# A change to a kernel

A Trainium2 kernel in Tile for eight cores. Each change is traced through the code before it is run; then its result is given, and at the end why.

## The inputs

From the reference program:

~~~python
D_MODEL = 1024
BATCH = 1
SEQ = 1024
DEPTH = 1
GRID_W = 64
CTX_LEN = 256
RET_HEADS = 4
RET_DV = D_MODEL // (2 * RET_HEADS)
RET_DK = RET_DV // 2
HG_HEADS = 4
HG_DV = D_MODEL // (2 * HG_HEADS)
HG_DK = HG_DV
RET_QK_W = RET_HEADS * RET_DK
RET_V_W = RET_HEADS * RET_DV
HG_K_W = HG_HEADS * HG_DK
HG_V_W = HG_HEADS * HG_DV
PROJ_WIDTHS = (RET_QK_W, RET_QK_W, RET_V_W, RET_V_W, HG_K_W, HG_K_W, HG_K_W, HG_V_W, HG_V_W)
PROJ_W = sum(PROJ_WIDTHS)
CHUNK = 64
ROPE_BASE = 10000.0
EPS = 1e-6
N_EXPERTS = 32
TOP_K = 4
D_FF = D_MODEL
SWIGLU_LIMIT = 7.0
SWIGLU_ALPHA = 1.702
MOE_BLOCK = 128
kernel_name = "hybrid_retention_hgrn2_moe_dit"
_drawn_inputs = setup_float32
def setup_float32(seed: int = 0) -> dict:
    key = jax.random.key(0)
    ks = jax.random.split(key, 20)
    f32 = jnp.float32
    sd = D_MODEL ** -0.5
    nrm = lambda k, s: jax.random.normal(k, s, f32)
    return {
        "x": nrm(ks[0], (BATCH, SEQ, D_MODEL)),
        "c": nrm(ks[1], (BATCH, D_MODEL)),
        "ctx": nrm(ks[2], (BATCH, CTX_LEN, D_MODEL)),
        "c_ctx": nrm(ks[3], (D_MODEL,)),
        "w_ada": nrm(ks[4], (DEPTH, D_MODEL, 6 * D_MODEL)) * sd,
        "b_ada": nrm(ks[5], (DEPTH, 6 * D_MODEL)) * 0.02,
        "norm_mix_w": 1.0 + 0.02 * nrm(ks[6], (DEPTH, D_MODEL)),
        "norm_ffn_w": 1.0 + 0.02 * nrm(ks[7], (DEPTH, D_MODEL)),
        "w_in": nrm(ks[8], (DEPTH, D_MODEL, PROJ_W)) * sd,
        "w_out": nrm(ks[9], (DEPTH, D_MODEL, D_MODEL)) * sd,
        "hg_lb": nrm(ks[10], (DEPTH + 1, 2, HG_K_W)) * 0.5,
        "hg_norm_w": 1.0 + 0.02 * nrm(ks[11], (DEPTH, HG_DV)),
        "router_w": nrm(ks[12], (DEPTH, D_MODEL, N_EXPERTS)) * sd,
        "router_b": nrm(ks[13], (DEPTH, N_EXPERTS)) * 0.01,
        "w1": nrm(ks[14], (DEPTH, N_EXPERTS, D_MODEL, 2 * D_FF)) * sd,
        "b1": nrm(ks[15], (DEPTH, N_EXPERTS, 2 * D_FF)) * 0.02,
        "w2": nrm(ks[16], (DEPTH, N_EXPERTS, D_FF, D_MODEL)) * (D_FF ** -0.5),
        "b2": nrm(ks[17], (DEPTH, N_EXPERTS, D_MODEL)) * 0.02,
        "norm_final_w": 1.0 + 0.02 * nrm(ks[18], (D_MODEL,)),
    }
def setup_float32(seed=0):
    import zlib
    import numpy as np
    out = dict(_drawn_inputs(seed))
    spreads = {}
    factors = {'hg_lb': 2.714,
     'hg_norm_w': 2.982,
     'router_b': 2.855,
     'b1': 6.587,
     'b2': 8.0,
     'norm_final_w': 2.874}
    for name, (base, spread) in spreads.items():
        noise = np.random.default_rng([zlib.crc32(name.encode()), seed]).standard_normal(out[name].shape)
        drawn = base * np.exp(spread * noise) if base else spread * noise
        out[name] = jnp.asarray(drawn.astype(out[name].dtype))
    for name, factor in factors.items():
        out[name] = (out[name] * factor).astype(out[name].dtype)
    return out
def setup_inputs():
    return {k: jnp.asarray(v).astype(jnp.bfloat16) for k, v in setup_float32(0).items()}
~~~

## The kernel

This version passes the check below. Parts that the changes do not touch are left out, as marked.

~~~python
import contextlib
import numpy as np
import ml_dtypes
import concourse.bass as bass
import concourse.tile as tile
from concourse import mybir
from concourse.kernels.custom_comms.mesh import (
    tile_mesh_allgather_device,
    tile_mesh_alltoall_device,
    tile_mesh_reducescatter_device,
)
BF = mybir.dt.bfloat16
F32 = mybir.dt.float32
I32 = mybir.dt.int32
U16 = mybir.dt.uint16
U32 = mybir.dt.uint32
ACT = mybir.ActivationFunctionType
OP = mybir.AluOpType
AX = mybir.AxisListType
GROUPS = [list(range(8))]
DEBUG = False
P = 128
D = 1024
CAP = 256
BIG = 8192.0
EPS = 1e-6
LB_FLOOR = 4.54e-5
def input_shard_spec():
    return {
        "w_ada": (None, None, ("core_a", "core_b", "hbm")),
        "b_ada": (None, ("core_a", "core_b", "hbm")),
        "w1": (None, None, None, None),
    }
def _tables():
    bf = ml_dtypes.bfloat16
    ident = np.eye(P, dtype=np.float32)
    anti = ident[::-1].copy()
    ia = np.stack([ident, anti]).astype(bf)
    n_freq = 16
    inv = 10000.0 ** (-np.arange(n_freq, dtype=np.float64) / n_freq)
    t = np.arange(1024)
    row, col = t // 64, t % 64
    ang = np.concatenate([row[:, None] * inv, col[:, None] * inv], axis=-1)
    cos, sin = np.cos(ang).T, np.sin(ang).T
    cosT = np.concatenate([cos, cos, cos, cos], 0)
    sinT = np.concatenate([-sin, sin, -sin, sin], 0)
    rope = np.zeros((2, P, 2, 1024), np.float32)
    for d in range(2):
        rope[d, :, 0] = cosT[:, ::-1] if d else cosT
        rope[d, :, 1] = sinT[:, ::-1] if d else sinT
    perm = np.zeros((P, P), np.float32)
    for m in range(P):
        perm[(m // 64) * 64 + (m % 64 + 32) % 64, m] = 1.0
    ksel = np.zeros((P, P), np.float32)
    for i in range(64):
        ksel[64 + i, i] = 1.0
    dec = np.zeros((8, P, 256), np.float32)
    cols = np.zeros((8, P, 8), np.float32)
    for pid in range(8):
        hd, dr = pid // 2, pid % 2
        lg = np.log1p(-(2.0 ** ((-6.0 if dr else -5.0) - 2.0 * hd)))
        s = np.arange(P)[:, None]
        tt = np.arange(P)[None, :]
        dec[pid, :, :P] = np.where(tt >= s, np.exp(lg * (tt - s)), 0.0) * 64 ** -0.5
        dec[pid, :, P:] = np.exp(lg * (np.arange(P) + 1))[None, :]
        cols[pid, :, 0] = np.exp(lg * (127 - np.arange(P))) * 64 ** -0.5
        cols[pid, :, 1] = np.exp(lg * (255 - np.arange(P))) * 64 ** -0.5
        cols[pid, :, 2] = np.exp(lg * 128)
        for j in range(4):
            cols[pid, :, 3 + j] = 4 * pid + j
        cols[pid, :, 7] = pid
    lt = np.triu(np.ones((P, P), np.float32), 1)
    consts = np.concatenate(
        [ident, anti, perm, ksel, lt, np.ones((P, P), np.float32),
         np.tile(np.arange(CAP, dtype=np.float32), (P, 1))], axis=1).astype(bf)
    causal = np.tile(np.triu(np.ones((P, P), np.uint16))[:, None, :], (1, 4, 1))
# ... lines 77 to 89 left out
def kernel(tc, ins, outs):
    nc = tc.nc
    pid = nc.partition_id()
    dr = pid % 2
    hd = pid // 2
    T = {k: nc.inline_tensor(v, name="tab_" + k) for k, v in _tables().items()}
    w1, w2 = ins["w1"], ins["w2"]
    part = nc.dram_tensor("moe_part", [1024 + P, D], BF)
    vall_d = nc.dram_tensor("v_all", [1024 + P, D], BF)
    ada_d = nc.dram_tensor("ada_all", [2, 8, 768], F32)
    ada_rows = ada_d[:, :, :].rearrange("w r f -> w (r f)")
    def dbg(name, ap, dt=F32):
        if DEBUG:
            shp = list(ap.shape)
            t = nc.dram_tensor("dbg_" + name, shp, dt)
            nc.sync.dma_start(out=t[tuple(slice(None) for _ in shp)], in_=ap)
    with (
        tc.sbuf_pool(name="keep", bufs=1) as keep,
        tc.sbuf_pool(name="wring", bufs=1) as wring,
        tc.psum_pool(name="psum", bufs=8) as psum,
        contextlib.ExitStack() as stack,
    ):
        def ps32(shape=None):
            return psum.tile([P, 512], F32, tag="ps", name="ps")
        def ps16():
            return psum.tile([P, 1024], BF, tag="ps", name="psb")
        cst = keep.tile([P, 6 * P + CAP], BF, name="cst")
        ident, anti, perm, ksel, ltri, ones = (cst[:, i * P:(i + 1) * P] for i in range(6))
        iota = cst[:, 6 * P:6 * P + CAP]
        cols = keep.tile([P, 8], F32, name="cols")
        meta = keep.tile([P, 64], F32, name="meta")
        trow = keep.tile([P, 8, 2], BF, name="trow")
        SYNC = mybir.DependencyInfo(mybir.DependencyClass.Sync, mybir.DependencyReason.DATA)
        pieces = []
        def w_dma(dst, src, after=None):
            r = nc.sync.dma_start(out=dst, in_=src)
            prev = after if after is not None else (pieces[-2] if len(pieces) > 1 else None)
            if prev is not None:
                tc.add_manual_dep(r.ins, prev.ins.name, SYNC, reason="paced weight stream")
            pieces.append(r)
        def load_w1(e, pool, after=None):
            a = pool.tile([P, 8, 2048], BF, tag="w1", name="w1t", bufs=2 if pool is wring else 1)
            src = w1[0, bass.ds(e, 1)].rearrange("o (k p) f -> p (o k) f", p=P)
            for q in range(4):
                w_dma(a[:, 2 * q:2 * q + 2], src[:, 2 * q:2 * q + 2], after if q == 0 else None)
            return a
        def load_w2(e, pool):
            b = pool.tile([P, 8, 1024], BF, tag="w2", name="w2t")
            src = w2[0, bass.ds(e, 1)].rearrange("o (k p) f -> p (o k) f", p=P)
            for q in range(2):
                w_dma(b[:, 4 * q:4 * q + 4], src[:, 4 * q:4 * q + 4])
            return b
        zero = keep.tile([P, 512], BF, name="zero")
        nc.scalar.preload_act_table_set("natural_log_exp_and_others")
        nc.gpsimd.memset(zero[:], 0.0)
        late_ctx = contextlib.ExitStack()
        stack.enter_context(late_ctx)
        with tc.sbuf_pool(name="mix", bufs=1) as mix, contextlib.ExitStack() as ctx:
            recv = mix.tile([P, 8, 384], BF, name="recv")
# ... lines 149 to 152 left out
            ct = pa.tile([P, 2, 8], BF, name="ct")
            nc.sync.dma_start(out=ct[:, 0, :], in_=ins["c"][0, :].rearrange("(p k) -> p k", p=P))
            nc.sync.dma_start(out=ct[:, 1, :], in_=ins["c_ctx"][:].rearrange("(p k) -> p k", p=P))
            wada = pa.tile([P, 8, 1280], BF, name="wada", tag="wu")[:, :, 0:768]
            wsrc = ins["w_ada"][0].rearrange("(p k) n -> p k n", p=P)
            for i in range(2):
                nc.sync.dma_start(out=wada[:, 4 * i:4 * i + 4], in_=wsrc[:, 4 * i:4 * i + 4])
            bada = pa.tile([2, 768], BF, name="bada")
            for i in range(2):
                nc.scalar.dma_start(out=bada[i:i + 1, :], in_=ins["b_ada"][:, :])
            ia = pa.tile([P, P], BF, name="ia")
            nc.scalar.dma_start(out=ia[:], in_=T["ia"][bass.ds(dr, 1)].rearrange("o p c -> (o p) c"))
            xs = []
            for i in range(10):
                xt = px.tile([P, D], BF, name=f"xt{i}")
                if i < 2:
                    src = ins["ctx"][0, bass.ds(i * P + dr * ((1 - 2 * i) * P), P), :]
                else:
                    j = i - 2
                    src = ins["x"][0, bass.ds(j * P + dr * ((7 - 2 * j) * P), P), :]
                nc.sync.dma_start(out=xt[:], in_=src)
                xs.append(xt)
            nc.gpsimd.dma_start(out=cst[:], in_=T["consts"][:, :])
            wt = pa.tile([P, 8, 768], BF, name="wt")
# ... lines 177 to 179 left out
            for o, n, off in wcols:
                nc.sync.dma_start(
                    out=wt[:, :, o:o + n],
                    in_=ins["w_in"][0, :, bass.ds(off, n)].rearrange("(k p) n -> p k n", p=P))
            nw = pa.tile([P, 8], BF, name="nw")
            hlb = pa.tile([P, 2], BF, name="hlb")
            hgn = mix.tile([P, 1], BF, name="hgn")
            with nc.allow_non_contiguous_dma(reason="column layout of a vector"):
                nc.gpsimd.dma_start(out=nw[:], in_=ins["norm_mix_w"][0, :].rearrange("(k p) -> p k", p=P))
                for i in range(2):
                    nc.gpsimd.dma_start(
                        out=hlb[:, i:i + 1],
                        in_=ins["hg_lb"][i, bass.ds(dr, 1), bass.ds(hd * 128, 128)].rearrange("o p -> p o"))
                nc.gpsimd.dma_start(out=hgn[:], in_=ins["hg_norm_w"][:, :].rearrange("o p -> p o"))
            nc.gpsimd.dma_start(out=cols[:], in_=T["cols"][bass.ds(pid, 1)].rearrange("o p c -> (o p) c"))
            rope = base.tile([P, 2, 1024], BF, name="rope")
            dec = base.tile([P, 256], BF, name="dec")
            causal = base.tile([P, 4, P], U16, name="causal")
            ce = pa.tile([P, 16], F32, name="ce")
# ... lines 199 to 202 left out
            cs = pa.tile([P, 2, 8], BF, name="cs")
            nc.vector.tensor_tensor(cs[:].rearrange("p a k -> p (a k)"), ce[:], ctf, OP.mult)
            mine = pa.tile([P, 768], F32, name="mine", tag="mine")[0:2, :]
# ... lines 206 to 210 left out
            for j in range(2):
                nc.vector.tensor_tensor(mine[:, j * 384:(j + 1) * 384], pts[j][:2, :384],
                                        bada[:, j * 384:(j + 1) * 384], OP.add)
            tile_mesh_allgather_device(tc, ada_d[:, :, :], mine, "R p f -> S p R f", replica_groups=GROUPS)
            a16 = pa.tile([16, 2, P], F32, name="a16")
            for w in range(2):
                nc.gpsimd.dma_start(out=a16[:, w, :], in_=ada_rows[w, 0:2 * D].rearrange("(a p) -> a p", p=P))
            idf = pa.tile([16, 16], F32, name="idf")
            nc.gpsimd.tensor_copy(idf[:], ident[:16, :16])
            pt = ps32()
            for w in range(2):
                nc.tensor.transpose(pt[:, w * 16:(w + 1) * 16], a16[:, w, :], idf[:])
            pv = pt[:, 0:32].rearrange("p (w a) -> p a w", w=2)
            sh1 = pa.tile([P, 8, 2], F32, name="sh1")
            a1 = pa.tile([P, 8, 2], F32, name="a1")
            got_ada = nc.vector.tensor_copy(sh1[:], pv[:, 0:8, :])
            nc.vector.tensor_scalar(a1[:], pv[:, 8:16, :], 1.0, None, OP.add)
            nc.vector.tensor_tensor(a1[:], a1[:], nw[:].unsqueeze(2).to_broadcast([P, 8, 2]), OP.mult)
            nc.sync.dma_start(out=rope[:], in_=T["rope"][bass.ds(dr, 1)].rearrange("o p a t -> (o p) a t"))
            nc.sync.dma_start(out=dec[:], in_=T["dec"][bass.ds(pid, 1)].rearrange("o p c -> (o p) c"))
            nc.sync.dma_start(out=causal[:], in_=T["causal"][:, :, :])
            nc.sync.dma_start(out=meta[:], in_=T["meta"][:, :])
            nc.sync.dma_start(out=trow[:], in_=T["trow"][:, :, :])
            wt1 = [load_w1(4 * pid, wring, after=got_ada)]
            wt2 = [load_w2(4 * pid, wring)]
            wt1.append(load_w1(4 * pid + 1, wring))
            for c in range(2):
                nc.sync.dma_start(out=part[:, c * 512:(c + 1) * 512].rearrange("(a p) f -> p a f", p=P),
                                  in_=zero[:].unsqueeze(1).to_broadcast([P, 9, 512]))
                nc.sync.dma_start(out=vall_d[1024:1024 + P, c * 512:(c + 1) * 512], in_=zero[:])
            lbc = base.tile([P, 4], F32, name="lbc")
            nc.vector.tensor_tensor(lbc[:, 0:1], hlb[:, 1:2], hlb[:, 0:1], OP.subtract)
# ... lines 243 to 248 left out
            ss = pa.tile([P, 10], F32, name="ss")
            rs = pa.tile([P, 10], F32, name="rs")
            epsc = keep.tile([P, 1], F32, name="epsc")
            nc.vector.memset(epsc[:], EPS)
            uT = pa.tile([P, 8, 1280], BF, name="uT", tag="wu")
# ... lines 254 to 256 left out
            for gi, (c0, nch) in enumerate(groups):
# ... lines 258 to 262 left out
                for c in range(c0, c0 + nch):
                    jr = px.tile([P, P], BF, name=f"jr{c}")
# ... lines 265 to 282 left out
            qk = base.tile([P, 1280], BF, name="qk")
            hq = base.tile([P, 1024], BF, name="hq")
            sig = base.tile([P, 1280], F32, name="sig")
            slot = [i + dr * (7 - 2 * i) for i in range(8)]
            def sigmoid(dst, src):
                nc.scalar.activation(out=dst, in_=src, func=ACT.Exp, scale=-1.0)
                nc.scalar.activation(out=dst, in_=dst, func=ACT.Ln, bias=1.0)
                nc.scalar.activation(out=dst, in_=dst, func=ACT.Exp, scale=-1.0)
            def project(o, gi):
# ... lines 292 to 299 left out
                elif o == 1:
                    sq = pa.tile([P, 768], F32, name="sq", tag="mine")
# ... lines 302 to 305 left out
            def project_tok(c):
                pt = ps32()
                nn = 384 if c > 1 else 256
                for k in range(8):
                    nc.tensor.matmul(pt[:, :nn], uT[:, k, c * P:(c + 1) * P], wt[:, k, 384:384 + nn],
                                     start=k == 0, stop=k == 7)
                nc.vector.tensor_copy(vt[:, c, :], pt[:, :256])
                if c > 1:
                    sg = pa.tile([P, P], F32, name="sg", tag="sg", bufs=1)
                    sigmoid(sg[:], pt[:, 256:384])
                    nc.vector.tensor_tensor(send[:, bass.ds(slot[c - 2], 1), 256:384].rearrange("p o f -> p (o f)"),
                                            pt[:, 256:384], sg[:], OP.mult)
# ... lines 318 to 327 left out
            kk = p2.tile([P, 1280], BF, name="kk")
# ... lines 329 to 331 left out
            b = p2.tile([P, 1280], F32, name="b")
            nc.vector.tensor_tensor_scan(b[:], ones[:, 0:1].to_broadcast([P, 1280]), la[:], 0.0, OP.mult, OP.add)
            vt = p2.tile([P, 10, 256], BF, name="vt")
            send = p2.tile([P, 8, 384], BF, name="send")
# ... lines 336 to 339 left out
            def etile():
                return p2.tile([P, 1024], F32, name="et", tag="et", bufs=2)
            def xtile():
                return p2.tile([P, 1024], BF, name="xe", tag="xe", bufs=2)
            qh = p2.tile([P, 1024], BF, name="qh")
            kh = p2.tile([P, 1280], BF, name="kh")
            nb = p2.tile([P, 8], F32, name="nb")
            dcy = p2.tile([P, 8], F32, name="dcy")
# ... lines 348 to 362 left out
            khT = p2.tile([P, 10, P], BF, name="khT")
            lev = {}
            for li, m in enumerate((64, 32, 16)):
                e = etile()
                v4 = lambda a: a.rearrange("p (g two m) -> p g two m", two=2, m=m)
                G = 512 // m
# ... lines 369 to 373 left out
                tm = p2.tile([P, 1024], BF, name=f"lev{m}")
# ... lines 375 to 382 left out
            q0 = p2.tile([P, 1024], BF, name="q0")
            k0 = p2.tile([P, 1024], BF, name="k0")
# ... lines 385 to 394 left out
            for c in range(10):
                dstp = pt if c < 8 else pt2
                nc.tensor.transpose(dstp[:, (c % 8) * P:(c % 8 + 1) * P], kh[:, c * P:(c + 1) * P], ident)
            nc.scalar.copy(khT[:, 0:8, :].rearrange("p c f -> p (c f)"), pt[:])
            nc.vector.tensor_copy(khT[:, 8:10, :].rearrange("p c f -> p (c f)"), pt2[:, 0:256])
            qkr = p2.tile([P, 1280], BF, name="qkr")
            for i in range(2):
                pt = ps32()
                nc.tensor.matmul(pt[:], perm, qk[:, 256 + i * 512:768 + i * 512], start=True, stop=True)
                rt = p2.tile([P, 512], BF, name="rt", tag="rt", bufs=1)
                rt2 = p2.tile([P, 512], BF, name="rt2", tag="rt2", bufs=1)
# ... lines 406 to 410 left out
            krT = p2.tile([64, 1024], BF, name="krT")
            qdT = p2.tile([64, 1024], BF, name="qdT")
# ... lines 413 to 416 left out
            nc.gpsimd.tensor_tensor(qdT[:].rearrange("p (c t) -> p c t", c=8),
                                    qkr[:64, 256:1280].rearrange("p (c t) -> p c t", c=8),
                                    dec[:64, P:2 * P].unsqueeze(1).to_broadcast([64, 8, P]), OP.mult)
            ktok = p2.tile([P, 10, 64], BF, name="ktok")
            pt = ps16()
            pt2 = ps16()
            for c in range(10):
                dstp = pt if c < 8 else pt2
                nc.tensor.transpose(dstp[:, (c % 8) * P:(c % 8 + 1) * P], qkr[:, c * P:(c + 1) * P], ident)
            v3 = pt[:].rearrange("p (c f) -> p c f", c=8)
            v32 = pt2[:].rearrange("p (c f) -> p c f", c=8)
# ... lines 428 to 432 left out
            hlat = late.tile([P, D], F32, name="hlat")
            g2r = late.tile([P, D], F32, name="g2r")
            gT = late.tile([32, 8, P], F32, name="gT", tag="gT")
            xn = late.tile([P, 2, D], BF, name="xn", tag="xn")
            xo, nff = xn[:, 0, :], xn[:, 1, :]
            nc.sync.dma_start(out=xo, in_=ins["x"][0, bass.ds(pid * P, P), :])
            nc.sync.dma_start(out=nff, in_=ins["norm_ffn_w"][0:1, :].partition_broadcast(P))
            rw = late.tile([P, 8, 32], BF, name="rw")
            nc.sync.dma_start(out=rw[:], in_=ins["router_w"][0].rearrange("(k p) e -> p k e", p=P))
            rb = late.tile([P, 32], BF, name="rb")
            nc.sync.dma_start(out=rb[:], in_=ins["router_b"][0:1, :].partition_broadcast(P))
            def row(t, v):
                nc.sync.dma_start(out=t[:], in_=ada_rows[0:1, v * D:(v + 1) * D].partition_broadcast(P))
            g1r = late.tile([P, D], F32, name="g1r", tag="r0")
            sh2r = late.tile([P, D], F32, name="sh2r", tag="r1")
            a2r = late.tile([P, D], F32, name="a2r", tag="r2")
# ... lines 449 to 454 left out
            rhs = late.tile([P, 5, 8, 6], BF, name="rhs")
# ... lines 456 to 459 left out
            idf32 = late.tile([P, P], F32, name="idf32")
            nc.gpsimd.tensor_copy(idf32[:], ident)
            on32 = late.tile([P, 32], F32, name="on32")
            nc.gpsimd.memset(on32[:], 1.0)
            br = late.tile([64, P], BF, name="br")
            nc.sync.dma_start(out=br[:], in_=ins["b1"][0, bass.ds(4 * pid, 4), :].rearrange("o (a p) -> (o a) p", p=P))
            bc4 = late.tile([P, 4, 16], F32, name="bc4")
            NL = CAP // P
            pr = p2.tile([P, 8, P], BF, name="pr")
            ph = p2.tile([P, 8, P], BF, name="ph")
            nc.gpsimd.memset(ph[:], 0.0)
            for i in range(2):
                pt = ps32()
                for c in range(4):
                    cc = (4 * i + c) * P
                    nc.tensor.matmul(pt[:, c * P:(c + 1) * P], k0[:, cc:cc + P], q0[:, cc:cc + P],
                                     start=True, stop=True)
                for m in (16, 32, 64):
                    for c in range(4):
                        cc = (4 * i + c) * P
                        for g in range(64 // m):
                            o = 2 * m * g
                            nc.tensor.matmul(pt[o:o + m, c * P + o + m:c * P + o + 2 * m],
                                             lev[m][:, cc + o:cc + o + m], lev[m][:, cc + o + m:cc + o + 2 * m],
                                             start=True, stop=True, skip_group_check=True)
                nc.vector.copy_predicated(ph[:, 4 * i:4 * i + 4, :], causal[:], pt[:].rearrange("p (c t) -> p c t", c=4))
                pt = ps32()
                for c in range(4):
                    cc = (4 * i + c) * P
                    nc.tensor.matmul(pt[:, c * P:(c + 1) * P], krT[:, cc:cc + P], qkr[:64, 256 + cc:256 + cc + P],
                                     start=True, stop=True)
                nc.vector.tensor_tensor(pr[:, 4 * i:4 * i + 4, :], pt[:].rearrange("p (c t) -> p c t", c=4),
                                        dec[:, 0:P].unsqueeze(1).to_broadcast([P, 4, P]), OP.mult)
            sr = p2.tile([64, P], F32, name="sr")
            sh = p2.tile([P, P], F32, name="sh")
# ... lines 495 to 502 left out
            for c in range(8):
                srb = p2.tile([64, P], BF, name="srb", tag="srb", bufs=2)
                shb = p2.tile([P, P], BF, name="shb", tag="shb", bufs=2)
# ... lines 506 to 521 left out
            dbg("send", send[:], BF)
            tile_mesh_alltoall_device(tc, recv[:], send[:], "R p S f -> S p R f", replica_groups=GROUPS)
            ctx.close()
            wring2 = late_ctx.enter_context(tc.sbuf_pool(name="wring2", bufs=1, side="right", reuse_waits="tile"))
            with tc.sbuf_pool(name="pb", bufs=1, reuse_waits="tile") as pb:
                wout = pb.tile([P, 8, D], BF, name="wout")
                nc.sync.dma_start(out=wout[:], in_=ins["w_out"][0].rearrange("(k p) n -> p k n", p=P))
                pt = ps16()
                nc.tensor.transpose(pt[:, 0:64], br[:], ident[:64, :64])
                nc.vector.tensor_copy(bc4[:].rearrange("p e a -> p (e a)"), pt[:, 0:64])
                nc.vector.tensor_scalar(bc4[:, :, 8:16], bc4[:, :, 8:16], 1.0, None, OP.add)
                ss8 = pb.tile([P, 8], F32, name="ss8")
                pos_ = []
                got_recv = None
                for i in range(2):
                    po = ps32()
                    r_ = nc.tensor.matmul(po[:], ident, recv[:, 4 * i:4 * i + 4:2, 0:256], start=True, stop=False)
                    got_recv = got_recv or r_
                    nc.tensor.matmul(po[:], anti, recv[:, 4 * i + 1:4 * i + 4:2, 0:256], start=False, stop=True)
                    sq = pb.tile([P, 512], F32, name="sq", tag="sqb", bufs=1)
# ... lines 542 to 548 left out
                m1 = pb.tile([P, 2, 4, P], F32, name="m1", tag="m1")
                for i in range(2):
                    nc.vector.tensor_tensor(
                        m1[:, :, 2 * i:2 * i + 2, :].rearrange("p y h f -> p h y f"),
                        pos_[i][:].rearrange("p (h y f) -> p h y f", h=2, y=2),
                        ss8[:, 4 * i:4 * i + 4].rearrange("p (h y) -> p h y", y=2).unsqueeze(3).to_broadcast([P, 2, 2, P]), OP.mult)
                m = pb.tile([P, 2, 4, P], BF, name="m", tag="mv")
                nc.vector.tensor_tensor(m[:, 0], m1[:, 0], recv[:, 0:8:2, 256:384], OP.mult)
# ... lines 557 to 559 left out
                for k in range(8):
                    nc.tensor.transpose(pt[:, k * P:(k + 1) * P], mf[:, k, :], ident)
                mT = pb.tile([P, 8, P], BF, name="mT", tag="mT")
                nc.scalar.copy(mT[:, 0:4, :].rearrange("p k t -> p (k t)"), pt[:, 0:512])
                nc.vector.tensor_scalar(mT[:, 4:8, :].rearrange("p k t -> p (k t)"), pt[:, 512:1024], hgn[:], None, OP.mult)
                wt2.append(load_w2(4 * pid + 1, wring2))
                tc.add_manual_dep(pieces[-2].ins, got_recv.ins.name, SYNC, reason="behind the exchange")
                wt1.append(load_w1(4 * pid + 2, wring2))
                hs2 = pb.tile([P, 2], F32, name="hs2")
                for j in range(2):
                    js = slice(j * 512, (j + 1) * 512)
                    py = ps32()
                    for k in range(8):
                        nc.tensor.matmul(py[:], mT[:, k, :], wout[:, k, js], start=k == 0, stop=k == 7)
                    nc.vector.tensor_tensor(hlat[:, js], py[:], g1r[:, js], OP.mult)
                    nc.vector.tensor_tensor(hlat[:, js], hlat[:, js], xo[:, js], OP.add)
                    jk = ps32()
                    nc.scalar.activation(out=jk[:, 0:512], in_=hlat[:, js], func=ACT.Square, accum_out=hs2[:, j:j + 1])
                vf = pb.tile([P, D], F32, name="vf", tag="m1")
                nc.vector.tensor_tensor(vf[:], hlat[:], a2r[:], OP.mult)
                rs2 = pb.tile([P, 1], F32, name="rs2")
                nc.vector.tensor_tensor(rs2[:], hs2[:, 0:1], hs2[:, 1:2], OP.add)
                nc.scalar.activation(out=rs2[:], in_=rs2[:], func=ACT.Ln, scale=1.0 / D, bias=epsc[:])
                nc.scalar.activation(out=rs2[:], in_=rs2[:], func=ACT.Exp, scale=-0.5)
                v = pb.tile([P, D], BF, name="v", tag="mv")
                for j in range(2):
                    js = slice(j * 512, (j + 1) * 512)
                    nc.vector.scalar_tensor_tensor(v[:, js], vf[:, js], rs2[:], sh2r[:, js], OP.mult, OP.add)
                dbg("v", v[:], BF)
                tile_mesh_allgather_device(tc, vall_d[0:1024, :], v[:], "R p f -> S (R p) f", replica_groups=GROUPS)
                pt = ps16()
                for k in range(8):
                    nc.tensor.transpose(pt[:, k * P:(k + 1) * P], v[:, k * P:(k + 1) * P], ident)
                vT = pb.tile([P, 8, P], BF, name="vT", tag="mT")
                nc.scalar.copy(vT[:].rearrange("p k t -> p (k t)"), pt[:])
# ... lines 595 to 597 left out
                lg = pb.tile([P, 32], F32, name="lg")
                nc.vector.tensor_tensor(lg[:], pl[:, 0:32], rb[:], OP.add)
                dbg("lg", lg[:])
                m8 = pb.tile([P, 8], F32, name="m8")
                nc.vector.max(m8[:], lg[:])
                lm = pb.tile([P, 32], F32, name="lm")
                nm = pb.tile([P, 1], F32, name="nm")
                nc.vector.tensor_scalar(nm[:], m8[:, 0:1], -1.0, None, OP.mult)
                nc.scalar.activation(out=lm[:], in_=lg[:], func=ACT.Exp, bias=nm[:])
                tc.keep_in_program_order(nc.scalar.preload_act_table_set("sigmoid_and_others"))
                gs = pb.tile([P, 1], F32, name="gs")
                ge = pb.tile([P, 32], F32, name="ge")
                nc.vector.scalar_tensor_tensor(ge[:], lg[:], m8[:, 3:4], lm[:], OP.is_ge, OP.mult, accum_out=gs[:])
                nc.vector.reciprocal(gs[:], gs[:])
                gmine = pb.tile([P, 32], F32, name="gmine")
# ... lines 613 to 615 left out
                gmT = pb.tile([32, P], F32, name="gmT")
                nc.vector.tensor_copy(gmT[:], ptg[:32, 0:P])
                tile_mesh_allgather_device(tc, gT[:], gmT[:], "R p f -> S p R f", replica_groups=GROUPS, stream="gate")
                b2t = pb.tile([32, D], BF, name="b2t")
                nc.gpsimd.dma_start(out=b2t[:], in_=ins["b2"][0])
                gl4 = g1r[:].bitcast(BF).rearrange("p (a h n) -> p a h n", a=4, h=2)
                ys4 = sh2r[:].bitcast(BF).rearrange("p (h n) -> p h n", h=NL)
# ... lines 623 to 627 left out
                gh = pb.tile([32, 2, P], BF, name="gh")
                nc.vector.tensor_copy(gh[:, 0, :], gmT[:])
                nc.vector.tensor_tensor(gh[:, 1, :], gmT[:], gh[:, 0, :], OP.subtract)
                for j in range(2):
                    js = slice(j * 512, (j + 1) * 512)
                    pq = ps32()
                    for z in range(2):
                        nc.tensor.matmul(pq[:], gh[:, z, :], b2t[:, js], start=z == 0, stop=z == 1)
                    t5 = pb.tile([P, 512], F32, name="t5", tag="t5", bufs=1)
                    nc.vector.tensor_tensor(t5[:], pq[:], g2r[:, js], OP.mult)
                    nc.vector.tensor_tensor(hlat[:, js], hlat[:, js], t5[:], OP.add)
        with tc.sbuf_pool(name="pc", bufs=1, reuse_waits="tile") as pc:
            pg = ps32()
            for i in range(8):
                nc.tensor.transpose(pg[:, i * 32:(i + 1) * 32], gT[:, i, :], idf32[:32, :32])
            mkb = pc.tile([P, 8, 32], BF, name="mkb")
            got_g = nc.vector.tensor_scalar(mkb[:].rearrange("p b e -> p (b e)"), pg[:, 0:256], 0.0, None, OP.is_gt)
            wt2.append(load_w2(4 * pid + 2, pc))
            tc.add_manual_dep(pieces[-2].ins, got_g.ins.name, SYNC, reason="behind the gates")
            gall = pc.tile([P, 8, 32], F32, name="gall")
            nc.scalar.copy(gall[:].rearrange("p b e -> p (b e)"), pg[:, 0:256])
            inv = pc.tile([P, 8, 32], F32, name="inv")
# ... lines 650 to 659 left out
            posb = pc.tile([P, 8, 32], F32, name="posb")
            nc.vector.tensor_tensor(posb[:].rearrange("p b e -> p (b e)"), inv[:].rearrange("p b e -> p (b e)"),
                                    pp[:, 0:256], OP.add)
            cnt = pc.tile([P, 32], F32, name="cnt")
            nc.scalar.copy(cnt[:], pcn[:, 0:32])
            rp4 = pc.tile([P, 8, 4], F32, name="rp4")
            nc.vector.tensor_copy(rp4[:], posb[:, :, bass.ds(4 * pid, 4)])
            gc4 = pc.tile([P, 4, 8], F32, name="gc4")
            nc.vector.tensor_copy(gc4[:].rearrange("p e b -> p b e"), gall[:, :, bass.ds(4 * pid, 4)])
            nc.vector.tensor_copy(rhs[:, 0:4, :, 2], gc4[:])
            nc.vector.tensor_tensor(rhs[:, 0:4, :, 3], gc4[:], rhs[:, 0:4, :, 2], OP.subtract)
            nf = pc.tile([P, 16], F32, name="nf")
            ni = pc.tile([P, 16], I32, name="ni")
            nc.vector.tensor_scalar(nf[:, 0:4], cnt[:, bass.ds(4 * pid, 4)], 1.0, float(CAP), OP.max, OP.min)
            nc.vector.tensor_scalar(nf[:, 4:8], nf[:, 0:4], float(P), 511.0, OP.is_gt, OP.mult)
            nc.vector.tensor_scalar(nf[:, 4:8], nf[:, 4:8], 1.0, None, OP.add)
            nc.vector.tensor_copy(ni[:, 0:8], nf[:, 0:8])
            CE = [mybir.EngineType.PE, mybir.EngineType.DVE, mybir.EngineType.Activation]
# ... lines 678 to 681 left out
            def lists(i, cols_):
# ... lines 683 to 690 left out
                li = pc.tile([P, NL, 3], F32, name="li", tag="li", bufs=3)
                nc.vector.tensor_reduce(li[:].rearrange("p h a -> p (h a)"),
                                        pi[:, 0:6 * NL].rearrange("p (h two) -> p h two", two=2), AX.X, OP.add)
                tr = pc.tile([P, NL], F32, name="tr", tag="tr", bufs=2)
                nc.vector.tensor_scalar(tr[:], li[:, :, 2], meta[:, 34:35], meta[:, 33:34], OP.mult, OP.add)
                ix = pc.tile([P, NL], I32, name="ix", tag="ix", bufs=5)
                nc.vector.tensor_tensor(ix[:], li[:, :, 0], tr[:], OP.add)
                xgs = []
                for hf in range(NL):
                    xg = pc.tile([P, D], BF, name="xg", tag="xg", bufs=8)
# ... lines 701 to 703 left out
                gcol = pc.tile([P, NL], F32, name="gcol", tag="gcol", bufs=5)
                nc.scalar.copy(gcol[:], li[:, :, 1])
                return gcol, ix, xgs
            def shapes(i, n, n2):
                regs = {}
                for eng, kinds in ((nc.tensor, (0, 1)), (nc.vector, (0,)), (nc.scalar, (0, 1))):
                    for kd in kinds:
                        r = eng.shape_register(2 * i + kd)
                        eng.move_shape([r], [((1, n if kd == 0 else n2),)])
                        regs[(eng, kd)] = r
                return regs
            def transposed(xgs):
                xT = pc.tile([P, 8, CAP], BF, name="xT", tag="xT", bufs=1)
                for hf, xg in enumerate(xgs):
                    pt = ps16()
                    for k in range(8):
                        nc.tensor.transpose(pt[:, k * P:(k + 1) * P], xg[:, k * P:(k + 1) * P], ident)
                    pv = pt[:].rearrange("p (k t) -> p k t", k=8)
                    nc.scalar.copy(xT[:, 0:4, hf * P:(hf + 1) * P], pv[:, 0:4])
                    nc.vector.tensor_copy(xT[:, 4:8, hf * P:(hf + 1) * P], pv[:, 4:8])
                return xT
            def ffn1(bc, xT, w1t, regs, hooks={}):
                rt, rv, ra = regs[(nc.tensor, 0)], regs[(nc.vector, 0)], regs[(nc.scalar, 0)]
                act = pc.tile([P, 8, CAP], BF, name="act", tag="act", bufs=1)
                for f in range(8):
                    h, b = f % 2, (f // 2) % 2
                    pgl = ps32()
                    for z in range(2):
                        o = pgl[:, z * CAP:(z + 1) * CAP].shape_from_register(rt)
                        for k in range(8):
                            nc.tensor.matmul(o, w1t[:, k, z * D + f * P:z * D + (f + 1) * P],
                                             xT[:, k, :].shape_from_register(rt), start=k == 0, stop=k == 7)
                    g, l, s = gbuf[b], lbuf[b], sbuf_[b]
                    nc.vector.tensor_scalar(g[:, h, :].shape_from_register(rv), pgl[:, 0:CAP].shape_from_register(rv),
                                            bc[:, f:f + 1], 7.0, OP.add, OP.min)
                    nc.scalar.activation(out=s[:, h, :].shape_from_register(ra), in_=g[:, h, :].shape_from_register(ra),
                                         func=ACT.Sigmoid, scale=1.702)
                    nc.vector.tensor_scalar(l[:, h, :].shape_from_register(rv), pgl[:, CAP:2 * CAP].shape_from_register(rv),
                                            bc[:, 8 + f:9 + f], 8.0, OP.add, OP.min)
                    if h == 1:
                        fl = lambda t: t.rearrange("p h n -> p (h n)")
                        a2 = act[:, f - 1:f + 1, :].rearrange("p h n -> p (h n)")
                        nc.vector.scalar_tensor_tensor(a2, fl(l), -6.0, fl(g), OP.max, OP.mult)
                        nc.vector.tensor_tensor(a2, a2, fl(s), OP.mult)
                    if f in hooks:
                        hooks[f]()
                return act
            def ffn2(act, gcol, ix, w2t, regs):
                pys = [[ps32() for j in range(2)] for hf in range(NL)]
                def dyn(ap, eng, hf):
                    kd = 1 if hf else 2
                    return ap.shape_from_register(regs[(eng, kd)]) if (eng, kd) in regs else ap
                for hf in range(NL):
                    for f in range(8):
                        for j in range(2):
                            nc.tensor.matmul(dyn(pys[hf][j][:], nc.tensor, hf), act[:, f, hf * P:(hf + 1) * P],
                                             dyn(w2t[:, f, j * 512:(j + 1) * 512], nc.tensor, hf), start=f == 0, stop=f == 7)
                for hf in range(NL):
                    ys = ysb[hf]
                    for j in range(2):
                        nc.scalar.activation(out=dyn(ys[:, j * 512:(j + 1) * 512], nc.scalar, hf),
                                             in_=dyn(pys[hf][j][:], nc.scalar, hf), func=ACT.Copy, scale=gcol[:, hf:hf + 1])
                    nc.gpsimd.indirect_dma_start(out=part[:, :],
                                                 out_offset=bass.IndirectOffsetOnAxis(ap=ix[:, hf:hf + 1].bitcast(U32), axis=0),
                                                 in_=ys, in_offset=None, compute_op=OP.add)
            tmp = pc.tile([P, 32], F32, name="tmp")
            nov = pc.tile([P, 32], F32, name="nov")
            oend = pc.tile([P, 32], F32, name="oend")
            obase = pc.tile([P, 32], F32, name="obase")
            totov = pc.tile([P, 1], I32, name="totov")
            rank = pc.tile([P, 1], F32, name="rank")
            def overflow_tables():
# ... lines 776 to 782 left out
                ld = pc.tile([P, 8], F32, name="ld")
                own = pc.tile([P, 4], F32, name="own")
                r8 = pc.tile([P, 8], F32, name="r8")
                nc.vector.tensor_scalar(tmp[:], cnt[:], float(CAP), None, OP.min)
                nc.vector.tensor_reduce(ld[:], tmp[:].rearrange("p (r e) -> p r e", e=4), AX.X, OP.add)
                nc.vector.scalar_tensor_tensor(ld[:], ld[:], 8.0, meta[:, 0:8], OP.mult, OP.add)
                nc.vector.tensor_copy(own[:, 0:1], ld[:, bass.ds(pid, 1)])
                nc.vector.tensor_scalar(r8[:], ld[:], own[:, 0:1], None, OP.is_lt)
                nc.vector.tensor_reduce(rank[:], r8[:], AX.X, OP.add)
            def overflow(base):
                o = pc.tile([P, 1], F32, name="oid", tag="oid", bufs=1)
                nc.vector.tensor_scalar(o[:], rank[:], float(base), None, OP.add)
                oh = pc.tile([P, 32], F32, name="oh", tag="oh", bufs=1)
                nc.vector.tensor_scalar(tmp[:], obase[:], o[:], None, OP.is_le)
                nc.vector.scalar_tensor_tensor(oh[:], oend[:], o[:], tmp[:], OP.is_gt, OP.mult)
                st = pc.tile([P, 4], F32, name="st", tag="st", bufs=1)
                t2 = pc.tile([P, 32], F32, name="t2", tag="t2", bufs=1)
# ... lines 800 to 817 left out
                sm = pc.tile([P, 1], F32, name="sm", tag="sm", bufs=1)
# ... lines 819 to 821 left out
                t3 = a2r[:, 512:768].rearrange("p (b e) -> p b e", e=32)
                ohb = oh[:].unsqueeze(1).to_broadcast([P, 8, 32])
                rp = pc.tile([P, 8], F32, name="rp", tag="rp", bufs=1)
                gc = pc.tile([P, 8], F32, name="gc", tag="gc", bufs=1)
# ... lines 826 to 831 left out
                nc.vector.tensor_tensor(rhs[:, 4, :, 3], gc[:], rhs[:, 4, :, 2], OP.subtract)
                e = nc.values_load(ni[0:1, 10:11], engines=[mybir.EngineType.SP, mybir.EngineType.Pool], min_val=0, max_val=31)
                bro = pc.tile([16, P], BF, name="bro", tag="bro", bufs=1)
                nc.gpsimd.dma_start(out=bro[:], in_=ins["b1"][0, bass.ds(e, 1), :].rearrange("o (a p) -> (o a) p", p=P))
                return e, bro, rp
            def overflow_list(bro, rp):
                pt = ps16()
                nc.tensor.transpose(pt[:, 0:16], bro[:], ident[:16, :16])
                bc = pc.tile([P, 16], F32, name="bco", tag="bco", bufs=1)
                nc.vector.tensor_copy(bc[:], pt[:, 0:16])
                nc.vector.tensor_scalar(bc[:, 8:16], bc[:, 8:16], 1.0, None, OP.add)
                ls = lists(4, [rp[:, bl:bl + 1] for bl in range(8)])
                return bc, ls
            def overflow_regs():
                n = nc.values_load(ni[0:1, 8:9], engines=CE, min_val=1, max_val=CAP)
                n2 = nc.values_load(ni[0:1, 9:10], engines=CE, min_val=1, max_val=512)
                n3 = nc.values_load(ni[0:1, 11:12], engines=CE, min_val=1, max_val=512)
                regs = shapes(4, n, n2)
                for eng in (nc.tensor, nc.scalar):
                    r = eng.shape_register(12)
                    eng.move_shape([r], [((1, n3),)])
                    regs[(eng, 2)] = r
                return regs
            def own_list(i):
                ls = lists(i, [rp4[:, bl, i:i + 1] for bl in range(8)])
                n = nc.values_load(ni[0:1, i:i + 1], engines=CE, min_val=1, max_val=CAP)
                n2 = nc.values_load(ni[0:1, 4 + i:5 + i], engines=CE, min_val=1, max_val=512)
                return ls, shapes(i, n, n2)
            L = [own_list(0)]
            xT = transposed(L[0][0][2])
            L.append(own_list(1))
            ovs = []
            def ov_first():
                overflow_tables()
                ovs.extend(overflow(0))
            hooks = [{0: lambda: L.append(own_list(2)), 2: lambda: L.append(own_list(3))}, {1: ov_first},
                     {3: lambda: ovs.append(overflow_list(ovs[1], ovs[2]))}, {}]
            for i in range(4):
                (gcol, ix, _), regs = L[i]
                act = ffn1(bc4[:, i, :], xT, wt1[i], regs, hooks[i])
                if i == 0:
                    wt1.append(load_w1(4 * pid + 3, wring))
                if i == 1:
                    ow1 = load_w1(ovs[0], wring)
                xT = transposed(L[i + 1][0][2] if i < 3 else ovs[3][1][2])
                ffn2(act, gcol, ix, wt2[i], regs)
                if i == 0:
                    wt2.append(load_w2(4 * pid + 3, wring))
                if i == 1:
                    ow2 = load_w2(ovs[0], wring2)
            bc, (gcol, ix, xgs) = ovs[3]
            nov_own = nc.values_load(ni[0:1, 12:13], min_val=0, max_val=1)
            with tc.If(nov_own > 0):
                regs = overflow_regs()
                ffn2(ffn1(bc, xT, ow1, regs), gcol, ix, ow2, regs)
            tot = nc.values_load(totov[0:1, 0:1], min_val=0, max_val=32)
            with tc.If(tot > 8):
                e2, bro, rp = overflow(8)
                bc, (gcol, ix, xgs) = overflow_list(bro, rp)
                regs = overflow_regs()
                w = load_w1(e2, wring)
                ow2 = load_w2(e2, wring2)
                ffn2(ffn1(bc, transposed(xgs), w, regs), gcol, ix, ow2, regs)
        tc.keep_in_program_order(nc.scalar.preload_act_table_set("natural_log_exp_and_others"))
        with tc.sbuf_pool(name="pe", bufs=1) as pe:
            yr = pe.tile([P, 8, D], BF, name="yr")
            tile_mesh_alltoall_device(tc, yr[:], part[0:1024, :], "R (S p) f -> S p R f", replica_groups=GROUPS)
            nfw = pe.tile([P, D], BF, name="nfw")
            nc.sync.dma_start(out=nfw[:], in_=ins["norm_final_w"][:].unsqueeze(0).partition_broadcast(P))
            fs = pe.tile([P, 2], F32, name="fs")
            fo = pe.tile([P, D], BF, name="fo")
            for j in range(2):
                js = slice(j * 512, (j + 1) * 512)
                t4 = pe.tile([P, 512], F32, name="t4", tag="t4", bufs=2)
                py = ps32()
                for r in range(8):
                    nc.tensor.matmul(py[:], ident, yr[:, r, js], start=r == 0, stop=r == 7)
                nc.vector.tensor_tensor(t4[:], g2r[:, js], py[:], OP.mult)
                nc.vector.tensor_tensor(hlat[:, js], hlat[:, js], t4[:], OP.add)
                jk = pe.tile([P, 512], BF, name="jk", tag="jkc", bufs=2)
                nc.scalar.activation(out=jk[:], in_=hlat[:, js], func=ACT.Square, accum_out=fs[:, j:j + 1])
            fr = pe.tile([P, 1], F32, name="fr")
            nc.vector.tensor_tensor(fr[:], fs[:, 0:1], fs[:, 1:2], OP.add)
            nc.scalar.activation(out=fr[:], in_=fr[:], func=ACT.Ln, scale=1.0 / D, bias=epsc[:])
            nc.scalar.activation(out=fr[:], in_=fr[:], func=ACT.Exp, scale=-0.5)
            nc.vector.scalar_tensor_tensor(fo[:], hlat[:], fr[:], nfw[:], OP.mult, OP.mult)
            fall = pe.tile([P, 8, D], BF, name="fall")
            tile_mesh_allgather_device(tc, fall[:], fo[:], "R p f -> S p R f", replica_groups=GROUPS)
            nc.sync.dma_start(out=outs[0][0].rearrange("(r p) f -> p r f", r=8), in_=fall[:])
~~~

## The check

Each version is built for the chip and then run in the instruction-level simulator with its race detector on. The run must end, and the outputs must be finite and agree with the reference within bounds. A version can fail by a data race, a semaphore race, a deadlock, NaN or inf, wrong values, a read of memory that it has not written, or a refusal by the build. The simulator fills memory that was never written with NaN and refuses most reads of bytes that still belong to an earlier tile. Tile gives a tile its slot at its first write; tiles of one tag take their slots in the order in which the code first writes them, while other ready work may be reordered; a deadlock over slots is found when the kernel is built. The race detector takes semaphore waits and drains, with what follows from them, as order. Queue order serves between TensorE's matmuls and transposes, except in the row-tile case below; on another engine it does not order a compute instruction's write after an earlier compute instruction's read, whatever the distance. It also counts as data races, when nothing orders them, two engines on one PSUM bank and 32-partition quadrant, reads included; two matmuls from different row tiles of one tiling mode into one bank and quadrant; and two Pool instructions in which different Q7 cores both read or both write the same 16 partitions, the cores being counted from each operand's start partition. A wait on an engine's compute instruction covers its earlier compute instructions. Most reads of SBUF or PSUM bytes last written under another tensor's name are refused, padding included.

## Change 1, to the kernel above

~~~diff
--- before.py
+++ after.py
@@ -4,10 +4,10 @@
 import concourse.bass as bass
 import concourse.tile as tile
 from concourse import mybir
+from concourse.libnrt import PhysicalAddress, get_dma_mask_from_physical, logical_to_physical_core_id
 from concourse.kernels.custom_comms.mesh import (
     tile_mesh_allgather_device,
     tile_mesh_alltoall_device,
-    tile_mesh_reducescatter_device,
 )
 BF = mybir.dt.bfloat16
 F32 = mybir.dt.float32
@@ -892,29 +892,45 @@
                 w = load_w1(e2, wring)
                 ow2 = load_w2(e2, wring2)
                 ffn2(ffn1(bc, transposed(xgs), w, regs), gcol, ix, ow2, regs)
-        tc.keep_in_program_order(nc.scalar.preload_act_table_set("natural_log_exp_and_others"))
         with tc.sbuf_pool(name="pe", bufs=1) as pe:
-            yr = pe.tile([P, 8, D], BF, name="yr")
-            tile_mesh_alltoall_device(tc, yr[:], part[0:1024, :], "R (S p) f -> S p R f", replica_groups=GROUPS)
             nfw = pe.tile([P, D], BF, name="nfw")
-            nc.sync.dma_start(out=nfw[:], in_=ins["norm_final_w"][:].unsqueeze(0).partition_broadcast(P))
+            nfw_in = nc.sync.dma_start(out=nfw[:], in_=ins["norm_final_w"][:].unsqueeze(0).partition_broadcast(P))
+            pre = nc.scalar.preload_act_table_set("natural_log_exp_and_others")
+            tc.add_manual_dep(pre.ins, nfw_in.ins.name, SYNC, reason="table switch behind the experts")
             fs = pe.tile([P, 2], F32, name="fs")
             fo = pe.tile([P, D], BF, name="fo")
+            yr = [pe.tile([P, 8, 512], BF, name=f"yr{j}") for j in range(2)]
+            with tc.collective(replica_groups=GROUPS, shared_outs=[y[:] for y in yr], sems=2) as cc:
+                incs = [cc.remote_dma_broadcast_einops(yr[j][:], part[0:1024, j * 512:(j + 1) * 512], remote_sem=cc.sems[j],
+                                                       rearrange="R (S p) f -> S p R f") for j in range(2)]
+                for j in range(2):
+                    cc.wait_inc(cc.sems[j], incs[j], acquire=[yr[j][:]])
             for j in range(2):
                 js = slice(j * 512, (j + 1) * 512)
                 t4 = pe.tile([P, 512], F32, name="t4", tag="t4", bufs=2)
                 py = ps32()
                 for r in range(8):
-                    nc.tensor.matmul(py[:], ident, yr[:, r, js], start=r == 0, stop=r == 7)
+                    nc.tensor.matmul(py[:], ident, yr[j][:, r, :], start=r == 0, stop=r == 7)
                 nc.vector.tensor_tensor(t4[:], g2r[:, js], py[:], OP.mult)
                 nc.vector.tensor_tensor(hlat[:, js], hlat[:, js], t4[:], OP.add)
                 jk = pe.tile([P, 512], BF, name="jk", tag="jkc", bufs=2)
                 nc.scalar.activation(out=jk[:], in_=hlat[:, js], func=ACT.Square, accum_out=fs[:, j:j + 1])
+            nc.vector.tensor_tensor(hlat[:], hlat[:], nfw[:], OP.mult)
             fr = pe.tile([P, 1], F32, name="fr")
             nc.vector.tensor_tensor(fr[:], fs[:, 0:1], fs[:, 1:2], OP.add)
             nc.scalar.activation(out=fr[:], in_=fr[:], func=ACT.Ln, scale=1.0 / D, bias=epsc[:])
             nc.scalar.activation(out=fr[:], in_=fr[:], func=ACT.Exp, scale=-0.5)
-            nc.vector.scalar_tensor_tensor(fo[:], hlat[:], fr[:], nfw[:], OP.mult, OP.mult)
+            nc.vector.tensor_scalar(fo[:], hlat[:], fr[:], None, OP.mult)
             fall = pe.tile([P, 8, D], BF, name="fall")
-            tile_mesh_allgather_device(tc, fall[:], fo[:], "R p f -> S p R f", replica_groups=GROUPS)
+            with tc.collective(replica_groups=GROUPS, shared_outs=[fall[:]], sems=1) as cc:
+                for arm in tc.SwitchCoreId([mybir.EngineType.Pool]):
+                    rank = arm.logical % 8
+                    node = arm.node_id_4
+                    phys = [logical_to_physical_core_id(arm.logical - rank + r, node) for r in range(8)]
+                    masks = [get_dma_mask_from_physical(p, phys[0]) for p in phys]
+                    to = PhysicalAddress.from_phys(phys[0])
+                    cc.remote_dma(fall[:, rank, :], fo[:], remote_sem=cc.sems[0], pid=to.pnc, routing_id=to.rid,
+                                  dma_engine_mask=masks[rank])
+                    if rank == 0:
+                        cc.wait_inc(cc.sems[0], sum(bin(m).count("1") for m in masks), acquire=[fall[:]])
             nc.sync.dma_start(out=outs[0][0].rearrange("(r p) f -> p r f", r=8), in_=fall[:])
~~~

### Trace

1. The diff, hunk by hunk.
- Imports: `tile_mesh_reducescatter_device` goes; three libnrt helpers come in.
- Table preload: it moves into `pe`, with a manual dependency on `nfw_in` replacing `keep_in_program_order`.
- `yr`: one `[P, 8, 1024]` tile becomes two `[P, 8, 512]` tiles, filled by one collective with two semaphores.
- Matmul operand: `yr[:, r, js]` becomes `yr[j][:, r, :]`.
- Final norm: an in-place multiply of `hlat` by `nfw`, then `tensor_scalar` by `fr` into `fo`.
- Final gather: `tile_mesh_allgather_device` into `fall` becomes a collective with one semaphore and a Pool switch over core ids. The closing store from `fall` is unchanged.

2. Import removal: does any printed line still call the removed name? Of the mesh helpers, the printed lines call only the allgather and alltoall ones. The new helper names are used only inside the last arm loop. This gives no finding.

3. Table preload: could it run before the experts' `ACT.Sigmoid` and leave the wrong table? `tc.add_manual_dep(pre.ins, nfw_in.ins.name, SYNC, ...)` puts it behind the load of `nfw`. `nfw` is a tile of `pe`, which opens after `pc` closes and takes no `reuse_waits="tile"`. The two `tc.If` blocks are discrete scheduling units. A late placement would touch only `Square` and the following `Ln` and `Exp`. The Trainium skill's page "ScalarE: Activation LUTs" says the back end normally places a load before each activation that needs one. Placement is chiefly a matter of cost, and no wrong value follows from these lines.

4. Split exchange, sizes: for j=0 the source is `part[0:1024, 0:512]`; for j=1 it is `part[0:1024, 512:1024]`. Under `R (S p) f -> S p R f` with S=8 and p=128, receiver S gets 128 rows from each sender R, 512 columns wide. That is `[128, 8, 512]`, matching each `yr[j]`. Each half is 8192 bytes per partition, so the pair equals the old 16384. Space does not grow.

5. Split exchange, order: can half 1's increments satisfy half 0's wait? `remote_sem=cc.sems[j]` gives each half its own semaphore. `cc.wait_inc(cc.sems[j], incs[j], acquire=[yr[j][:]])` waits for the count returned by that same call. There is no shared count, and the `acquire` names the tile that the matmuls then read. Can `part` be sent before the experts' accumulating DMAs finish? Those name `out=part[:, :]`, and the sends read `part` inside the traced context, so the dependency is on a printed tensor. The semaphore suspicion closes with the per-half `remote_sem`.

6. Matmul loop: at j=0, r=0 starts the group; r=1 to 6 accumulate; r=7 stops. Each writes `py[:]`, 512 fp32 or one 2 KiB bank. At j=1 a new `py` comes from the eight-buffer ring. All operands are full 128-partition bf16 slices in SBUF. `t4` has two buffers for two trips. The operands are legal.

7. Final norm: does `hlat = hlat * nfw` overtake the `Square` reads? `nc.scalar.activation(... in_=hlat[:, js] ...)` is an earlier tracked read on another engine, so Tile holds the full-width write behind both halves. `fs` therefore contains sums of unscaled squares. `fo = hlat * fr` equals the old triple product except for the order of multiplication. `hlat` is F32, `nfw` is BF and `fr[:]` is a `[P, 1]` F32 pointer scalar, all in SBUF. Values hold.

8. Name `rank`: the arm loop rebinds the name used by closures `overflow_tables` and `overflow`. Their last calls, including `overflow(8)`, are traced before `pe` opens. The rebinding arrives too late to alter them.

9. Final gather, senders: `phys[0]` is the target in every arm through `to = PhysicalAddress.from_phys(phys[0])`. Core 0 writes `fall[:, 0, :]` on core 0; core 3 writes `fall[:, 3, :]` on core 0; core 7 writes `fall[:, 7, :]` on core 0. Each slice is `[128, 1024]`, matching `fo`. Each sender uses `masks[rank]`, and core 0 waits for the sum of all eight popcounts. If each engine in a mask adds one, the count is exact. Core 0's `fall` is complete after the wait.

10. Final gather, other cores: who writes `fall` on core 3? The old allgather gave every core all eight slices. Now every `remote_dma` has `phys[0]` as destination, so no transfer addresses core 1 to 7. `if rank == 0:` also limits the wait and its `acquire=[fall[:]]` to core 0. No memset, copy or load into `fall` is printed.

11. The reader: `nc.sync.dma_start(out=outs[0][0]..., in_=fall[:])` stands outside the arm loop and outside any `tc.If`. It runs on all eight cores and reads all 8 × 1024 bf16 values, 16384 bytes per partition. On core 0 these are the gathered rows. On core 3 none of these bytes has been written under the name `fall`.

12. What do those bytes hold on core 3? `pe` follows `pc`, whose `w2t` (16 KiB), eight `xg` slots (16 KiB), `xT` and `act` were written there or nearby. Exact addresses cannot be formed from the printed lines. Either the bytes still belong to an earlier tile, whose read is refused, or they were never written and hold NaN. Could `shared_outs=[fall[:]]` count as a write on every core? It names the buffer offered to peers; no data lands on cores 1 to 7. No printed line closes this.

13. Weighing: the split exchange, norm and preload close. The remaining fault is certain on every schedule: seven cores store from a `fall` that nothing fills. The first failure met would be the read of stale or unwritten bytes; a NaN in the output would only follow it. The remaining doubt is whether the simulator treats a shared output as owned on every core and whether only core 0's result is compared. The forecast is a refused read of `fall`.

Verdict before the run: it reads memory that it has not written, or goes out of bounds (chance of passing: 33 in 100).

### Result

The version read memory that it had not written, or went out of bounds.

~~~text
concourse.bass_interp.WorkerFailure: Worker process crashed during simulation: 3 (exit code 1), 5 (exit code 1), 7 (exit code 1), 8 (exit code 1)
Worker 3 raised RuntimeError: Attempt to read data for sbuf tensor fall_3461 (id: 264) accessed memory that's potentially conflicting with
- t5_1217 (line 636, id: 162)
- gcol_1322 (line 704, id: 184)
- xg_1417 (line 700, 
~~~

## Trying a fix

Steps 10 to 12 found it: workers 3, 5, 7 and 8 read `fall_3461` (id 264), unfilled there, over `t5_1217` (line 636), `gcol_1322` (704) and `xg_1417` (700); the list is cut. Every core stores, so all need slices; guarding the store would leave `outs` unwritten on seven.

~~~diff
--- before.py
+++ after.py
@@ -923,14 +923,4 @@
             nc.vector.tensor_scalar(fo[:], hlat[:], fr[:], None, OP.mult)
             fall = pe.tile([P, 8, D], BF, name="fall")
-            with tc.collective(replica_groups=GROUPS, shared_outs=[fall[:]], sems=1) as cc:
-                for arm in tc.SwitchCoreId([mybir.EngineType.Pool]):
-                    rank = arm.logical % 8
-                    node = arm.node_id_4
-                    phys = [logical_to_physical_core_id(arm.logical - rank + r, node) for r in range(8)]
-                    masks = [get_dma_mask_from_physical(p, phys[0]) for p in phys]
-                    to = PhysicalAddress.from_phys(phys[0])
-                    cc.remote_dma(fall[:, rank, :], fo[:], remote_sem=cc.sems[0], pid=to.pnc, routing_id=to.rid,
-                                  dma_engine_mask=masks[rank])
-                    if rank == 0:
-                        cc.wait_inc(cc.sems[0], sum(bin(m).count("1") for m in masks), acquire=[fall[:]])
+            tile_mesh_allgather_device(tc, fall[:], fo[:], "R p f -> S p R f", replica_groups=GROUPS)
             nc.sync.dma_start(out=outs[0][0].rearrange("(r p) f -> p r f", r=8), in_=fall[:])
~~~

Each core receives eight `[128, 1024]` slices, which fill the 16384 bytes per partition that its store reads, so the refused read should go. The split exchange, late preload and early `nfw` product stay. No tile grows. The remaining risk is a fault in those parts that the refused read hid, chiefly the two counts on `cc.sems` or rounding in the reordered product; both looked sound in steps 5 and 7, so a pass is likely. Chance of passing: 90 in 100.

The patched version passed the check.

The run confirms that filling `fall` on every core cures the refused read; the patched version was not run on a chip. The try says that workers 3, 5, 7 and 8 all read `fall_3461`; the message prints that read for worker 3 alone and gives only an exit code for the other three. The patch gives up the gather to one core, one part of the change, and leaves its three libnrt names unused. "Every core stores, so all need slices" is too strong: no run shows that seven further outputs are needed. The other hunks passed together with it.

## Why change 1 failed

The deciding rule is the check's: most reads of SBUF or PSUM bytes last written under another tensor's name are refused, this store's read of `fall` among them. The announced count gave the seven cores no protection: where an arm announces none, the join pads the semaphore up to the largest, so the store is let through although no data has come. Before the change the allgather filled every core's tile.

On a chip nothing refuses such a read. Seven cores would copy leftover SBUF bytes into their own `outs[0]`: wrong data there, assuming that each core's output is its own. If all eight named one buffer, those stores would also compete with core 0's good rows. The printed code does not say which holds (not run).

The trace in hindsight. The forecast was right, and by the true cause: steps 9 to 11 decided it.

Steps 5 and 9 are loose where they let `cc.wait_inc` itself wait: it executes nothing here and only declares the count, and it is the core's later reads and writes of the buffers in `acquire=` that wait for it. Step 10 is false where it says that `if rank == 0:` limits the wait to core 0: it limits the declaration, while the store after the join waits on every core for the largest count, which the padding supplies on the other seven. The sizes recount: `[128, 8, 512]` in bf16 is 8192 bytes per partition, `fall` 16384.

Step 12 left open whether the bytes were stale or unwritten; the message shows stale ones, with `xg` among them as guessed. Step 13's doubt about `shared_outs` also closes: it does not count as a write on a core to which nothing is sent. Its other doubt, whether only core 0's result is compared, is not tested by the patched version, which fills every core. Step 9's "If each engine in a mask adds one" rested on an assumption that the patched version does not test, because it drops that count. Step 3 leaned partly on unseen scheduling, but reached no fault.

To carry over. When an all-core gather is replaced by sends to one core, list for each core who writes the receiving tile, and check that every later reader of that tile runs only on a core that was filled.
